# A change to a kernel

A Trainium2 kernel in Tile. Each change is traced through the code before it is run; then its result is given, and at the end why.

## The inputs

From the reference program:

~~~python
D_MODEL = 1024
BATCH = 1
SEQ = 512
DEPTH = 2
GRID_W = 64
CTX_LEN = 256
N_ADA = 9
EPS = 1e-6
NEG_INF = -1e30
ROPE_BASE = 10000.0
D_FF = ((8 * D_MODEL // 3 + 127) // 128) * 128
HEAD_DIM = 64
NA_HEADS = 4
NA_WIN_ROWS = 8
NA_WIN_COLS = 16
NA_QBLOCK_COLS = 16
NA_KBLOCK_COLS = 32
D_A = NA_HEADS * HEAD_DIM
GM_GROUPS = 4
GM_WIDTH = 64
GM_CHUNK = 128
D_B = GM_GROUPS * GM_WIDTH
DA_HEADS = 4
DA_QK_DIM = 64
DA_V_DIM = 2 * DA_QK_DIM
DA_QBLOCK = 128
D_C = DA_HEADS * DA_V_DIM
D_QK_C = DA_HEADS * 2 * DA_QK_DIM
D_MIX = D_A + D_B + D_C
SPLIT_SIZES = (D_A, D_A, D_A, D_B, D_B, D_QK_C, D_QK_C, D_C)
SPLIT_POINTS = (D_A, 2 * D_A, 3 * D_A, 3 * D_A + D_B, 3 * D_A + 2 * D_B,
                3 * D_A + 2 * D_B + D_QK_C, 3 * D_A + 2 * D_B + 2 * D_QK_C)
D_IN = 3 * D_A + 2 * D_B + 2 * D_QK_C + D_C
kernel_name = "hybrid_natten_gmlp_diffattn_dit_block"
_first_inputs = setup_inputs
_narrow_inputs = setup_inputs
~~~

The reference program's inputs, by name, type and shape:

~~~text
x: float32 [1, 512, 1024]
c: float32 [1, 1024]
ctx: float32 [1, 256, 1024]
c_ctx: float32 [1024]
w_ada: float32 [2, 1024, 9216]
b_ada: float32 [2, 9216]
ffn1_w1: float32 [2, 1024, 2816]
ffn1_w3: float32 [2, 1024, 2816]
ffn1_w2: float32 [2, 2816, 1024]
w_in: float32 [2, 1024, 2816]
w_out: float32 [2, 1024, 1024]
na_rpb: float32 [2, 4, 15, 31]
gm_ws: float32 [2, 4, 128, 128]
gm_bs: float32 [2, 4, 128]
gm_norm: float32 [2, 4, 64]
da_lq1: float32 [2, 64]
da_lk1: float32 [2, 64]
da_lq2: float32 [2, 64]
da_lk2: float32 [2, 64]
da_subln: float32 [2, 128]
ffn2_w1: float32 [2, 1024, 2816]
ffn2_w3: float32 [2, 1024, 2816]
ffn2_w2: float32 [2, 2816, 1024]
final_norm: float32 [1024]
~~~

## The kernel

This version passes the check below. Parts that the changes do not touch are left out, as marked.

~~~python
import math
from contextlib import ExitStack
import numpy as np
import concourse.bass as bass
import concourse.tile as tile
from concourse import mybir
from concourse._compat import with_exitstack
from concourse.masks import make_identity
F32 = mybir.dt.float32
F32R = mybir.dt.float32r
AF = mybir.ActivationFunctionType
ALU = mybir.AluOpType
AX = mybir.AxisListType
PSUM = bass.MemoryType.PSUM
DRAM = bass.MemoryType.DRAM
P = 128
D = 1024
NK = D // P
DFF = 2816
NF = DFF // P
LAT = 512
CTX = 256
TOK = LAT + CTX
DEPTH = 2
NH = 4
GRID = 64
EPS = 1e-6
NEG = -1e30
UB = 6
UW = UB * P
AW = 512
NADA = 9 * NK
LEAD = 2 * NK
OFF = {"qa": 0, "ka": 256, "va": 512, "ub": 768, "vb": 1024, "qd": 1280, "kd": 1792, "vd": 2304}
KC0 = [min(max(16 * j - 8, 0), GRID - 32) for j in range(4)]
CL = (0, LAT, 0)
CC = (LAT, CTX, 1)
CLA = (0, 256, 0)
CLB = (256, 256, 0)
GROUPS = [[0, 1]] + [list(range(a, a + 4)) for a in range(2, NF, 4)]
def ffn_steps():
    seq = [("up2", [0, 1])]
    nxt = 2
    for g in GROUPS:
        while nxt <= min(g[-1] + 1, NF - 1):
            seq.append(("up", [nxt]))
            nxt += 1
        seq.append(("down", g))
    return seq
def att_blocks(l):
    c0 = {n: o // P for n, o in OFF.items()}
    seq = []
    for k in range(NK):
        seq += [("win", l, 0, k, c0["va"]), ("win", l, 0, k, c0["va"] + 1)]
        seq += [("win", l, 0, k, c0["qa"]), ("win", l, 0, k, c0["ka"])]
    def nat(name, i):
        return [("win", l, 0, k, c0[name] + 2 * i + j) for k in range(NK) for j in range(2)]
    def col(name, i):
        return [("win", l, 0, k, c0[name] + i) for k in range(NK)]
    seq += nat("vb", 0) + col("ub", 0) + col("ub", 1) + col("qa", 1) + col("ka", 1)
    for h in range(NH):
        if h % 2 == 0:
            seq += nat("vd", h // 2)
        seq += col("kd", h) + col("qd", h)
    for part in (range(0, 4), range(4, NK)):
        for d in range(NK):
            seq += [("wout", l, 0, k, d) for k in part]
    return seq
def stream_order():
    order = []
    for l in range(DEPTH):
        for which in (1, 2):
            for kind, ffs in ffn_steps():
                if kind == "up2":
                    for k in range(NK):
                        for ff in ffs:
                            order += [("w1", l, which, k, ff), ("w3", l, which, k, ff)]
                elif kind == "up":
                    for w in ("w1", "w3"):
                        order += [(w, l, which, k, ffs[0]) for k in range(NK)]
                else:
                    for d in range(NK):
                        order += [("w2", l, which, ff, d) for ff in ffs]
# ... lines 84 to 86 left out
ORDER = stream_order()
POS = {b: i for i, b in enumerate(ORDER)}
NU = -(-len(ORDER) // UB)
class Weights:
    def __init__(self, nc, big, rawp, src):
        self.nc, self.big, self.rawp, self.src = nc, big, rawp, src
        self.raw, self.tiles = {}, {}
        self.dma_at = self.conv_at = self.cur = 0
        self.ahead_by = 4
    def _dma(self, u):
        while self.dma_at <= min(u, NU - 1):
            t = self.rawp.tile([P, UW], F32, name="wraw", tag="raw")
            self.nc.sync.dma_start(out=t, in_=self.src[self.dma_at])
            self.raw[self.dma_at] = t
            self.dma_at += 1
    def _conv(self, u):
        nc = self.nc
        while self.conv_at <= min(u, NU - 1):
            self._dma(self.conv_at + 2)
            raw = self.raw.pop(self.conv_at)
            t = self.big.tile([P, 2, UW], F32R, name="w", tag="T6")
            nc.scalar.activation(t[:, 0], raw, AF.Copy)
            nc.gpsimd.tensor_tensor(t[:, 1], raw, t[:, 0].bitcast(F32), ALU.subtract)
            self.tiles[self.conv_at] = t
            self.conv_at += 1
    def ahead(self, limit=None):
        if self.conv_at <= self.cur + (self.ahead_by if limit is None else limit):
            self._conv(self.conv_at)
    def get(self, key, n=1):
        i = POS[key]
        u, o = divmod(i, UB)
        self.cur = max(self.cur, u)
        self._conv(u)
        t = self.tiles[u]
        return t[:, 0, o * P : (o + n) * P], t[:, 1, o * P : (o + n) * P]
@with_exitstack
def trunk(ctx: ExitStack, tc, a, out):
    nc = tc.nc
    big = ctx.enter_context(tc.tile_pool(name="big", bufs=27))
    rawp = ctx.enter_context(tc.tile_pool(name="rawp", bufs=5))
    tmpp = ctx.enter_context(tc.tile_pool(name="tmpp", bufs=6))
    accp = ctx.enter_context(tc.tile_pool(name="accp", bufs=2))
    cst = ctx.enter_context(tc.tile_pool(name="cst", bufs=1))
    sml = ctx.enter_context(tc.tile_pool(name="sml", bufs=4))
    psA = ctx.enter_context(tc.tile_pool(name="psA", bufs=2, space=PSUM))
    psB = ctx.enter_context(tc.tile_pool(name="psB", bufs=4, space=PSUM))
    drp = ctx.enter_context(tc.tile_pool(name="drp", bufs=1, space=DRAM))
    ctx.enter_context(tc.manual_schedule())
    def t6(shape, dt, name):
        return big.tile(shape, dt, name=name, tag="T6")
    def tmp(n, name="tmp"):
        return tmpp.tile([P, n], F32, name=name, tag="tmp")
    def bank(shape=(P, 512), name="bk"):
        return psB.tile(list(shape), F32, name=name, tag="B")
    def banks(name="bks"):
        return psA.tile([P, 2, 512], F32, name=name, tag="A")
    def small(n, name):
        return sml.tile([P, n], F32, name=name, tag=name)
    def f(ap):
        return ap.bitcast(F32)
    def touch(func):
        nc.scalar.activation(spare, ones[:, 0:1], func)
    def split(hi, lo, src, scale=None):
        if scale is None:
            nc.scalar.activation(hi, src, AF.Copy)
            nc.vector.tensor_tensor(lo, src, f(hi), ALU.subtract)
        else:
            nc.scalar.activation(hi, src, AF.Copy, scale=scale)
            nc.vector.scalar_tensor_tensor(lo, src, scale, f(hi), ALU.mult, ALU.subtract)
    def mm3(o, s, m, first, last):
        nc.tensor.matmul(o, s[0], m[0], start=first, stop=False)
        nc.tensor.matmul(o, s[0], m[1], start=False, stop=False)
        nc.tensor.matmul(o, s[1], m[0], start=False, stop=last)
    def pair(t, cols, rows=slice(None)):
        return t[rows, 0, cols], t[rows, 1, cols]
    ident = cst.tile([P, P], F32, name="ident")
    make_identity(nc, ident)
    ones = cst.tile([P, P], F32, name="ones")
    nc.vector.memset(ones, 1.0)
    spare = cst.tile([P, 1], F32, name="spare")
    mhalf = cst.tile([P, 24], F32, name="mhalf")
    nc.vector.memset(mhalf, -0.5)
    cT = cst.tile([P, NK, 2], F32, name="cT")
    cpad = tmp(NK * 32, "cpad").rearrange("p (k w) -> p k w", w=32)
    nc.vector.memset(cpad, 0.0)
    sel = cst.tile([P, 2], F32, name="sel")
    nc.vector.tensor_reduce(sel, ident.rearrange("p (j w) -> p w j", w=32)[:, 0:2], AX.X, ALU.add)
    cB = cst.tile([P, 2, 2, AW], F32, name="cB")
    part = cst.tile([P, NK, 4], F32, name="part")
    bada = cst.tile([P, DEPTH, 72], F32, name="bada")
    modT = [cst.tile([P, 72, 2], F32, name=f"modT{l}") for l in range(DEPTH)]
    s1 = [cst.tile([P, 3, NK, 2], F32, name=f"s1_{l}") for l in range(DEPTH)]
    gt = [cst.tile([P, 3, NK, 2], F32, name=f"gt_{l}") for l in range(DEPTH)]
    fin = cst.tile([P, NK], F32, name="fin")
    subg = cst.tile([P, DEPTH], F32, name="subg")
    lam = cst.tile([P, DEPTH], F32, name="lam")
    nc.sync.dma_start(out=cT, in_=a["cT"])
    nc.sync.dma_start(out=bada, in_=a["badaT"])
    class Ada:
        def __init__(self):
            self.units = [(l, n) for l in range(DEPTH) for n in range(NADA)][LEAD:]
            self.at = self.dma_at = 0
            self.raw = {}
            self.done = {(0, m) for m in range(2)}
        def fetch(self, u):
            while self.dma_at <= min(u, len(self.units) - 1):
                l, n = self.units[self.dma_at]
                t = t6([P, 3, AW], F32, "araw")
                nc.sync.dma_start(out=t[:, 0:2], in_=a["wadaT"][l, n])
                self.raw[self.dma_at] = t
                self.dma_at += 1
        def unit(self):
            if self.at >= len(self.units):
                return
            l, n = self.units[self.at]
            self.fetch(self.at)
            raw = self.raw.pop(self.at)
            self.at += 1
            for v in range(2):
                for h in range(2):
                    nc.vector.tensor_tensor_reduce(
                        out=raw[:, 2],
                        in0=raw[:, h],
                        in1=cB[:, v, h],
                        op0=ALU.mult,
                        op1=ALU.add,
                        scale=1.0,
                        scalar=0.0,
                        accum_out=part[:, n % NK, 2 * v + h : 2 * v + h + 1],
                    )
            if n % NK == NK - 1:
                m = n // NK
                sums = small(2 * NK, "asum")
                halves = part.rearrange("p c (v h) -> p c v h", h=2)
                s2 = sums.rearrange("p (c v) -> p c v", v=2)
                nc.vector.tensor_tensor(s2, halves[:, :, :, 0], halves[:, :, :, 1], ALU.add)
                self.store(l, NK * m, NK, sums)
                self.done.add((l, m))
        def store(self, l, c0, n, src):
            nc.vector.tensor_tensor(
                modT[l][:, c0 : c0 + n, :],
                src.rearrange("p (c v) -> p c v", v=2),
                bada[:, l, c0 : c0 + n, None].to_broadcast([P, n, 2]),
                ALU.add,
            )
        def need(self, l, m):
            while (l, m) not in self.done:
                self.unit()
            self.derive(l, m, 0, NK)
        def derive(self, l, m, k0, n):
            src = modT[l][:, 8 * m + k0 : 8 * m + k0 + n, :]
            if m % 3 == 1:
                nc.vector.tensor_scalar(s1[l][:, m // 3, k0 : k0 + n], src, 1.0, None, ALU.add)
            elif m % 3 == 2:
                nc.vector.tensor_scalar(gt[l][:, m // 3, k0 : k0 + n], src, 1.0 if m == 5 else 0.5, None, ALU.mult)
    ada = Ada()
    W = Weights(nc, big, rawp, a["wst"])
    X = [None] * 4
    def xs(d, ch):
        return X[d // 2][:, d % 2, ch[0] : ch[0] + ch[1]]
    class Norm:
        def __init__(self, ch):
            self.ch = ch
            self.acc = accp.tile([P, ch[1]], F32, name="acc", tag="acc")
            self.n, self.sq = 0, None
        def add(self, src):
            n = self.ch[1]
            if self.n == 0:
                nc.scalar.activation(self.acc, src, AF.Square)
            else:
                sq = tmp(n, "sq")
                nc.scalar.activation(sq, src, AF.Square)
                self.push()
                self.sq = sq
            self.n += 1
        def push(self):
            if self.sq is not None:
                nc.vector.tensor_tensor(self.acc, self.acc, self.sq, ALU.add)
                self.sq = None
        def root(self, count):
            self.push()
            nt = self.ch[1] // P
            self.bc = ps = bank(name="bc")
            for t in range(nt):
                nc.tensor.matmul(ps[:, t : t + 1], self.acc[:, t * P : (t + 1) * P], ones[:, 0:1], start=True, stop=True)
            self.rs = rstd(ps[:, 0:nt], nt, count)
        def spread(self):
            spread(self.rs, self.ch[1] // P, self.bc)
    def rstd(src, n, count):
        ms = small(24, "ms")
        nc.vector.tensor_scalar(ms[:, 0:n], src, 1.0 / count, EPS, ALU.mult, ALU.add)
        rs = small(24, "rs")
        nc.gpsimd.tensor_tensor(rs[:, 0:n], ms[:, 0:n], mhalf[:, 0:n], ALU.pow)
        return rs
    def diag(rs, n, c0=0):
        dg = tmp(512, "dg")
        nc.vector.tensor_tensor(
            dg[:, 0 : n * P].rearrange("p (t q) -> p t q", q=P),
            ident[:, None, :].to_broadcast([P, n, P]),
            rs[:, c0 : c0 + n, None].to_broadcast([P, n, P]),
            ALU.mult,
        )
        return dg
    def spread(rs, n, ps):
        dg = diag(rs, n)
        nc.tensor.matmul(ps[:, 0 : n * P], ones, dg[:, 0 : n * P], start=True, stop=True)
        return ps
    def norm_gen(nm, xn, l, sub, run=NK):
        c0, n, v = nm.ch
        nm.root(D)
        yield
        nm.spread()
        yield
        sh = [modT[l][:, 24 * sub + k, v : v + 1] for k in range(NK)]
        last = None
        def low(k, val):
            hi, lo = pair(xn[k], slice(c0, c0 + n))
            nc.vector.scalar_tensor_tensor(lo, val, sh[k], f(hi), ALU.add, ALU.subtract)
        for k in range(NK):
            val = tmp(n, "val")
            nc.vector.scalar_tensor_tensor(val, xs(k, nm.ch), s1[l][:, sub, k, v : v + 1], nm.bc[:, 0:n], ALU.mult, ALU.mult)
            nc.scalar.activation(xn[k][:, 0, c0 : c0 + n], val, AF.Identity, bias=sh[k])
            if last is not None:
                low(*last)
                yield
            last = (k, val)
            if k % run == run - 1:
                low(*last)
                last = None
                yield
    def drain(g):
        for _ in g:
            pass
    class Prep:
        def __init__(self, chs, l=None, sub=None):
            self.chs, self.l, self.sub = chs, l, sub
            if l is not None:
                ada.need(l, 3 * sub)
                ada.need(l, 3 * sub + 1)
                self.xn = new_xn()
            self.gens = []
        def start(self, nm):
            nm.push()
            self.gens.append(norm_gen(nm, self.xn, self.l, self.sub))
        def tick(self, seg, step):
            for c, g in enumerate(self.gens):
                n = 0
                if len(self.chs) > 2:
                    n = step in (1, 6) if seg == c + 1 else seg == c + 2
                elif c == 0:
                    n = (0, 1, 0, 0, 1, 1, 1, 1)[step] if seg == 1 else 2
                elif seg == 2:
                    n = (0, 0, 0, 1, 0, 1, 4, 4)[step]
                for _ in range(n):
                    next(g, None)
        def finish(self, c):
            drain(self.gens[c])
    PACE, PACE0 = (0, 1, 1), (2, 1, 1)
    def up_tail(ps1, ps3, n, g, c0):
        s = tmp(n, "silu")
        nc.scalar.activation(s, ps1, AF.Silu)
        nc.vector.tensor_tensor(s, s, ps3, ALU.mult)
        hi, lo = pair(g, slice(c0, c0 + n))
        split(hi, lo, s)
    def up2_gen(l, which, ffs, ch, xn, G):
        c0, n, v = ch
        ps = [banks("up") for _ in ffs]
        touch(AF.Silu)
        for k in range(NK):
            for i, ff in enumerate(ffs):
                for w in range(2):
# ... lines 358 to 369 left out
    def up_gen(l, which, ff, ch, xn, G):
        c0, n, v = ch
        if n > 256:
            ps = banks("up")
        else:
            ps = bank((P, 2, 256), "upc")
        for w in range(2):
            for k in range(NK):
                mm3(
                    ps[:, w, 0:n],
                    W.get((("w1", "w3")[w], l, which, k, ff)),
                    pair(xn[k], slice(c0, c0 + n)),
                    k == 0,
                    k == NK - 1,
                )
                if k % 4 == 3:
                    W.ahead()
                    if w and k == NK - 1:
                        up_tail(ps[:, 0, 0:n], ps[:, 1, 0:n], n, G[ff], c0)
                    yield
    def gate_add(ps, l, sub, d, ch):
        x = xs(d, ch)
        nc.vector.scalar_tensor_tensor(x, ps, gt[l][:, sub, d, ch[2] : ch[2] + 1], x, ALU.mult, ALU.add)
    def down_gen(l, which, ffs, ch, G, nm):
        c0, n, v = ch
        sub = 0 if which == 1 else 2
        for d in range(NK):
            ps = bank(name="dn")
            for i, ff in enumerate(ffs):
                mm3(
                    ps[:, 0:n],
                    W.get(("w2", l, which, ff, d)),
                    pair(G[ff], slice(c0, c0 + n)),
                    i == 0,
                    i == len(ffs) - 1,
                )
            W.ahead()
            gate_add(ps[:, 0:n], l, sub, d, ch)
            if nm is not None:
                nm.add(xs(d, ch))
            yield
    def new_xn():
        return [t6([P, 2, TOK], F32R, "xn") for _ in range(NK)]
    def ffn(l, which, whole, prep, after, per, late=None):
        sub = 0 if which == 1 else 2
        G = {}
        W.ahead_by = 4
        xn, chs = prep.xn, prep.chs
        hooks = NF - 2 + len(GROUPS) - 1
        stop = min(ada.at + (4 if late else 0) + per[0] + (per[1] + per[2]) * hooks, len(ada.units))
        def more(n):
            for _ in range(n):
                if ada.at < stop:
                    ada.unit()
            ada.fetch(min(ada.at + 1, stop - 1))
        for kind, ffs in ffn_steps():
            if kind == "up2":
                for ff in ffs:
                    G[ff] = t6([P, 2, TOK], F32R, "g")
                for c, ch in enumerate(chs):
                    seg = len(chs) + c
                    if c == 0 or late is not None:
                        for step, _ in enumerate(up2_gen(l, which, ffs, ch, xn, G)):
                            if step < NK:
                                prep.tick(seg, step)
                            if c and step % 2:
                                more(1)
                        if c == 0 and late is not None:
                            G[2] = t6([P, 2, TOK], F32R, "g")
                            for step, _ in enumerate(up_gen(l, which, 2, ch, xn, G)):
                                prep.tick(0, step)
                    else:
                        prep.finish(c)
                        for i, ff in enumerate(ffs):
                            for step, _ in enumerate(up_gen(l, which, ff, ch, xn, G)):
                                prep.tick(seg, 4 * i + step)
                if late is not None:
                    late()
                more(per[0])
            elif kind == "up":
                begun = ffs[0] in G
                if not begun:
                    G[ffs[0]] = t6([P, 2, TOK], F32R, "g")
                for ch in whole[1:] if begun else whole:
                    drain(up_gen(l, which, ffs[0], ch, xn, G))
                    more(per[1 if ch is CL else 2])
            elif ffs[-1] < NF - 1:
                if ffs[0] == 0:
                    ada.need(l, 3 * sub + 2)
                for ch in whole:
                    drain(down_gen(l, which, ffs, ch, G, None))
                    more(per[1 if ch is CL else 2])
                for ff in ffs:
                    del G[ff]
            else:
                xn.clear()
                nxt = after()
                for c, ch in enumerate(nxt.chs):
                    nm = Norm(ch)
                    for step, _ in enumerate(down_gen(l, which, ffs, ch, G, nm)):
                        nxt.tick(c, step)
                    nxt.start(nm)
                return nxt
    class Filler:
        def __init__(self):
            self.queue, self.timed, self.done = [], [], set()
            self.cur = None
            self.credit, self.ratio = 0.0, 1.0
        def add(self, tag, gen):
            self.queue.append((tag, gen))
        def step(self):
            for t in list(self.timed):
                t[0] -= 1
# ... lines 483 to 485 left out
            if self.cur is None:
                if not self.queue:
                    return None
                self.cur = self.queue.pop(0)
            cost = next(self.cur[1], None)
            if cost is None:
                self.done.add(self.cur[0])
# ... lines 493 to 495 left out
        def until(self, tag):
            while tag not in self.done:
                self.step()
        def spend(self, cost):
            self.credit += cost * self.ratio
            while self.credit > 0:
                c = self.step()
                if c is None:
                    return
                self.credit -= c
        def later(self, n, fn):
            self.timed.append([n, fn])
        def finish(self):
            while self.step() is not None or self.timed:
                pass
    def attention(l, prep, after):
        xn = prep.xn
        both = l < DEPTH - 1
        W.ahead_by = 2
        lam_init = 0.8 - 0.6 * math.exp(-0.3 * l)
        xsave = drp.tile([4, P, 2, TOK], F32, name=f"xsave{l}")
        msave = drp.tile([4, P, 2, TOK], F32, name=f"msave{l}")
        vsave = drp.tile([LAT, 2, 256], F32, name=f"vsave{l}")
        qch = [CL, CC] if both else [CL]
        ncol = TOK if both else LAT
        F = Filler()
        def save(tile_, i):
            nc.sync.dma_start(out=msave[i, :, :, 0:ncol], in_=f(tile_[:, :, 0:ncol]))
        def cols(ch):
            return slice(ch[0], ch[0] + ch[1])
        def wkey(name, k, i=0):
            return ("win", l, 0, k, OFF[name] // P + i)
        def nat_mm(ps, tt, k, name, i):
            mm3(ps, pair(xn[k], slice(tt * P, (tt + 1) * P)), W.get(wkey(name, k, 2 * i), 2), k == 0, k == NK - 1)
        def col_mm(ps, ch, k, name, i):
            mm3(ps[:, 0 : ch[1]], W.get(wkey(name, k, i)), pair(xn[k], cols(ch)), k == 0, k == NK - 1)
        def nat_gen(name, i, tts, use):
            for tt in tts:
                ps = bank(name="nat")
                for k in range(NK):
                    nat_mm(ps[:, 0:256], tt, k, name, i)
                    if k == 4:
                        W.ahead()
                use(tt, ps[:, 0:256])
                yield 2620
        def col_gen(name, i, chs, use):
            for ch in chs:
                ps = bank(name="tp")
                for k in range(NK):
                    col_mm(ps, ch, k, name, i)
                    if k % 4 == 3:
                        W.ahead()
                        if ch is CL and k == 3:
                            yield 2590
                use(ch, ps[:, 0 : ch[1]])
                yield 2600
        stage = [t6([P, 2, 2, 256], F32R, "vst") for _ in range(2)]
        vac = t6([P, 2, 2, 256], F32R, "vac")
        qa, ka = {}, {}
        mixa, mixb, mixc = {}, {}, {}
        def va_use(tt, ps):
            dst = stage[tt // 2][:, tt % 2] if tt < 4 else vac[:, tt - 4]
            split(dst[:, 0], dst[:, 1], ps)
        def qk_use(t, scale):
            def use(ch, ps):
                c0, n, v = ch
                hi, lo = pair(t, cols(ch))
                if scale is not None and v == 0:
                    q = tmp(n, "qj")
                    r = n // GRID
                    nc.scalar.activation(
# ... lines 567 to 577 left out
        def qk_na(i):
            qa[i], ka[i] = t6([P, 2, TOK], F32R, "qa"), t6([P, 2, TOK], F32R, "ka")
            return qk_use(qa[i], 0.125), qk_use(ka[i], None)
        use_q, use_k = qk_na(0)
        for c, ch in enumerate(prep.chs):
# ... lines 583 to 623 left out
        class NaUnit:
            def __init__(self, th, j, ctxq):
                self.th, self.j, self.ctxq, self.o = th, j, ctxq, None
                self.cost = 1700 if ctxq else 3500
            def prefetch(self):
                if not self.ctxq:
                    self.bias = rawp.tile([P, 3, 256], F32, name="nbias", tag="raw")
                    nc.sync.dma_start(out=self.bias, in_=a["nab"][l, self.th, self.j])
# ... lines 632 to 674 left out
            def s0b(self):
                n = 256 if self.ctxq else 512
                rs = small(2, "nrs")
                nc.vector.reciprocal(rs, self.ss)
                for h in range(2):
                    nc.vector.tensor_scalar(self.p[h][:, 0:n], self.p[h][:, 0:n], rs[:, h : h + 1], None, ALU.mult)
            def s1(self):
                nk = 2 if self.ctxq else 4
                self.pt = [t6([P, 4, 256], F32R, "npt") for _ in range(2)]
                for k0 in range(0, nk, 2):
                    ps = bank((P, 2, 256), "nat")
                    for i in range(2):
                        for h in range(2):
                            nc.tensor.transpose(
                                ps[:, i, h * P : (h + 1) * P], self.p[h][:, (k0 + i) * P : (k0 + i + 1) * P], ident
                            )
                    split(self.pt[0][:, k0 : k0 + 2], self.pt[1][:, k0 : k0 + 2], ps)
                self.p = None
# ... lines 693 to 734 left out
        def vb_use(tt, ps):
            nc.scalar.activation(gv[:, tt], ps, AF.Gelu)
            sq = tmp(256, "gsq")
            nc.scalar.activation(sq, gv[:, tt], AF.Square)
            nc.vector.tensor_reduce(sums[:, 4 * tt : 4 * tt + 4], sq.rearrange("p (g w) -> p g w", w=64), AX.X, ALU.add)
        def ub_use(i):
            def use(ch, ps):
                nc.scalar.activation(gu[:, i, cols(ch)], ps, AF.Gelu)
            return use
        def qk1_gen():
            uq, uk = qk_na(1)
            yield from col_gen("qa", 1, qch, uq)
            yield from col_gen("ka", 1, [CL, CC], uk)
# ... lines 748 to 753 left out
        def load_windows():
            src = vsave.rearrange("(h r c) e d -> h r c (e d)", h=2, c=GRID)
            for j in range(4):
                for half in range(2):
                    i = 2 * j + half
                    for r in range(4):
                        nc.sync.dma_start(
                            out=f(vaw[i // 3][32 * r : 32 * r + 32, i % 3]).rearrange("p e d -> p (e d)"),
                            in_=src[half, r, KC0[j] : KC0[j] + 32],
                        )
        load_windows()
        rs = rstd(sums[:, 0 : 4 * nt], 4 * nt, 64)
# ... lines 766 to 806 left out
        def vd_gen(i):
            vd[i] = [t6([P, 3, 2, 256], F32R, "vd") for _ in range(2)]
            def use(tt, ps):
                dst = vd[i][tt // 3][:, tt % 3]
                split(dst[:, 0], dst[:, 1], ps)
            yield from nat_gen("vd", i, range(6), use)
# ... lines 813 to 826 left out
                def turn():
                    nc.gpsimd.tensor_tensor(sw, sw, rope[:, 1], ALU.mult)
                    nc.vector.tensor_tensor(r, r, rope[:, 0], ALU.mult)
                def add():
                    nc.vector.tensor_tensor(r, r, sw, ALU.add)
                    nc.scalar.activation(hi, r, AF.Copy)
                def low():
                    nc.vector.tensor_tensor(lo, r, f(hi), ALU.subtract)
                    store[h] = t
                    F.done.add(f"{name}{h}")
# ... lines 837 to 845 left out
        def shared_bank(name, of):
            box = {}
            def get(j):
                if of(j) not in box:
                    box[of(j)] = bank((P, 2, 256), name)
                return box[of(j)]
            return get
        units = []
# ... lines 854 to 862 left out
        first.o, units[0] = units[0].o, first
        pts, craw = {}, {}
        class DiffUnit:
            def __init__(self, h, qt, last):
                self.h, self.qt, self.last, self.ctxq = h, qt, last, qt >= 4
                self.n = 256 if self.ctxq else TOK
                self.cost = 1900 if self.ctxq else 3600
            def prefetch(self):
                pass
            def s0(self):
# ... lines 873 to 877 left out
                rows = [slice(0, 64), slice(64, 128)]
                self.e = t6([P, 2, TOK], F32, "e")
                self.ss = small(2, "dss")
                nmx = small(2, "dmx")
                parts = ((0, 0, 0), (0, 1, 1), (1, 0, 2))
                if self.ctxq:
                    ps = banks("sc")
                    for x, y, z in parts:
                        for c in range(2):
                            nc.tensor.matmul(
                                ps[:, c, 0:256], q[rows[c], x, qc], k[rows[c], y, LAT:TOK], start=z == 0, stop=z == 2
                            )
                    nc.vector.tensor_reduce(nmx, ps[:, :, 0:256], AX.X, ALU.max, negate=True)
                    for c in range(2):
                        nc.scalar.activation(
# ... lines 893 to 896 left out
                for x, y, z in parts:
                    for ks in (slice(0, LAT), slice(LAT, TOK)):
                        for c in range(2):
                            nc.tensor.matmul(pss[c][:, ks], q[rows[c], x, qc], k[rows[c], y, ks], start=z == 0, stop=z == 2)
                for c in range(2):
                    nc.vector.tensor_reduce(nmx[:, c : c + 1], pss[c][:, 0:TOK], AX.X, ALU.max, negate=True)
                    nc.scalar.activation(
                        self.e[:, c], pss[c][:, 0:TOK], AF.Exp, bias=nmx[:, c : c + 1], accum_out=self.ss[:, c : c + 1]
                    )
            def s0b(self):
                n = self.n
                rs = small(2, "drs")
                nc.vector.reciprocal(rs, self.ss)
                e0, e1 = self.e[:, 0, 0:n], self.e[:, 1, 0:n]
                nc.vector.tensor_scalar(e1, e1, rs[:, 1:2], lam[:, l : l + 1], ALU.mult, ALU.mult)
                nc.vector.scalar_tensor_tensor(e0, e0, rs[:, 0:1], e1, ALU.mult, ALU.subtract)
            def s1(self):
                key = (self.h, self.qt // 2)
                if key not in pts:
                    pts[key] = [t6([P, 6, 256], F32R, "pt") for _ in range(2)]
                hi, lo = pts[key]
                q0 = (self.qt % 2) * P
                nkt = self.n // P
                for k0 in range(0, nkt, 3):
                    m = min(3, nkt - k0)
                    ps = bank(name="dt")
                    for i in range(m):
                        nc.tensor.transpose(
                            ps[:, i * P : (i + 1) * P], self.e[:, 0, (k0 + i) * P : (k0 + i + 1) * P], ident
                        )
# ... lines 927 to 929 left out
            def s2(self):
# ... lines 931 to 936 left out
                for i, tt in enumerate(kts):
                    v = [vd[h // 2][tt // 3][:, tt % 3, e, (h % 2) * P : (h % 2) * P + P] for e in range(2)]
                    mm3(o[:, 0:256], v, (hi[:, i], lo[:, i]), i == 0, i == len(kts) - 1)
                c0 = (self.qt - 1) * P
                nc.scalar.activation(craw[h][:, c0 : c0 + 256], o[:, 0:256], AF.Copy)
                if self.last:
                    qd.pop(h)
                    kd.pop(h)
                    if h % 2:
                        vd.pop(h // 2)
                    tails.append(sub_norm(h))
        class Lazy(dict):
            def __missing__(self, i):
                self[i] = t6([P, 2, TOK], F32, "craw")
                return self[i]
        crt = Lazy()
        for h in range(NH):
            qts = ([4, 5] if both else []) + list(range(4))
            units += [DiffUnit(h, qt, qt == qts[-1]) for qt in qts]
        def sub_norm(h):
            src = craw.pop(h)
            m = t6([P, 2, TOK], F32R, "mixc")
            parts = [(0, 4)] + ([(4, 2)] if both else [])
            sqs = []
            for t0, n in parts:
                sqs.append(tmp(512, "ssq"))
                nc.scalar.activation(sqs[-1][:, 0 : n * P], src[:, t0 * P : (t0 + n) * P], AF.Square)
            yield
            st = bank(name="sst")
            for (t0, n), sq in zip(parts, sqs):
                for t in range(n):
                    nc.tensor.matmul(st[:, t0 + t : t0 + t + 1], sq[:, t * P : (t + 1) * P], ones[:, 0:1], start=True, stop=True)
            del sqs, sq
            nn = 6 if both else 4
            rs = rstd(st[:, 0:nn], nn, P)
            yield
            for t0, n in parts:
                dg = diag(rs, n, t0)
                yield
                bc = bank(name="sbc")
                nc.tensor.matmul(bc[:, 0 : n * P], ones, dg[:, 0 : n * P], start=True, stop=True)
                c = slice(t0 * P, (t0 + n) * P)
                val = tmp(512, "sval")
                nc.vector.scalar_tensor_tensor(
                    val[:, 0 : n * P], src[:, c], subg[:, l : l + 1], bc[:, 0 : n * P], ALU.mult, ALU.mult
                )
                nc.scalar.activation(m[:, 0, c], val[:, 0 : n * P], AF.Copy)
                yield
                nc.vector.tensor_tensor(m[:, 1, c], val[:, 0 : n * P], f(m[:, 0, c]), ALU.subtract)
                del val, dg
            if h % 2:
                del crt[h // 2]
            mixc[h] = m
        mixes = [None] * NK
        def reload_mixes():
            for i, k in ((0, 2), (1, 3), (2, 0), (3, 1)):
                mixes[k] = t6([P, 2, TOK], F32R, "mix")
                nc.sync.dma_start(out=f(mixes[k][:, :, 0:ncol]), in_=msave[i, :, :, 0:ncol])
            yield 0.0
        def reload_x():
            for k in range(NK):
                xn[k] = None
            for d2 in range(4):
                X[d2] = t6([P, 2, TOK], F32, "x")
                nc.sync.dma_start(out=X[d2], in_=xsave[d2])
            ada.need(l, 5)
            yield 5000.0
        def out_tile(d, ch, part):
            c0, n, v = ch
            ps = bank(name="op")
            for i, k in enumerate(part):
                mm3(ps[:, 0:n], W.get(("wout", l, 0, k, d)), pair(mixes[k], slice(c0, c0 + n)), i == 0, i == len(part) - 1)
            W.ahead()
            gate_add(ps[:, 0:n], l, 1, d, ch)
        def out_gen():
            for d in range(NK):
                for ch in qch:
                    out_tile(d, ch, range(0, 4))
                    yield 2600 if ch is CL else 1310
        F.queue.insert(len(F.queue) - 1, ("mixes", reload_mixes()))
        F.add("x", reload_x())
        F.add("outa", out_gen())
        tails = []
        N = len(units)
        fill = 104000.0 + (21000.0 if both else 0.0)
        F.ratio = 0.86 * fill / sum(u.cost for u in units)
        F.credit = 0.0
        for i in range(N + 2):
            if i + 1 < N:
                units[i + 1].prefetch()
            if i < N:
                units[i].s0()
            cost = units[min(i, N - 1)].cost
            F.spend(cost / 2)
            if 0 <= i - 2:
                units[i - 2].s2()
            F.spend(cost / 2)
            if i < N:
                units[i].s0b()
            if 0 <= i - 1 < N:
                units[i - 1].s1()
            for t in list(tails):
                if next(t, t) is t:
                    tails.remove(t)
        del vaw, vac
        while tails:
            F.step()
            for t in list(tails):
                if next(t, t) is t:
                    tails.remove(t)
        F.finish()
        del rope
        for h in range(NH):
            mixes[4 + h] = mixc[h]
        nxt = after()
        for c, ch in enumerate(nxt.chs):
            nm = Norm(ch)
            for d in range(NK):
                out_tile(d, ch, range(4, NK))
                nm.add(xs(d, ch))
                nxt.tick(c, d)
            nxt.start(nm)
        return nxt
    nc.scalar.activation(cT, cT, AF.Silu)
    nc.vector.tensor_copy(cpad[:, :, 0:2], cT)
    for d2 in range(4):
        X[d2] = t6([P, 2, TOK], F32, "x")
        nc.sync.dma_start(out=X[d2][:, :, 0:LAT], in_=a["xT"][:, 2 * d2 : 2 * d2 + 2, 0:LAT])
    first, rows, lv = {}, {}, []
    def fetch_first(c):
        first[c] = [t6([P, 2, AW], F32, "ada0") for _ in range(4)]
        for i, t in enumerate(first[c]):
            nc.sync.dma_start(out=t, in_=a["wada"][c, 2 * i : 2 * i + 2].rearrange("k p n -> p k n"))
    def first_ada(c):
        ps = bank(name="ada0ps")
        for k in range(NK):
            j = k % 4
            nc.tensor.matmul(
                ps[32 * j : 32 * j + 32],
                cpad[:, k, :],
                first[c][k // 2][:, k % 2],
                start=k < 4,
                stop=k >= 4,
                tile_position=(0, 32 * j),
            )
        del first[c]
        row = tmp(AW, "adarow")
        nc.scalar.activation(row, ps, AF.Copy)
        rows[c] = row
    def first_map(c):
        row = rows.pop(c)
        ps = bank(name="ada0t")
        for i in range(4):
            nc.tensor.matmul(ps[:, 2 * i : 2 * i + 2], row[:, i * P : (i + 1) * P], sel, start=True, stop=True)
        for m in range(2):
            ada.store(0, 8 * m + 2 * c, 2, ps[:, 4 * m : 4 * m + 4])
        ada.derive(0, 1, 2 * c, 2)
    for c in range(3):
        fetch_first(c)
        W._dma(c)
    nL, nC = Norm(CL), Norm(CC)
    for d in range(NK):
        nL.add(xs(d, CL))
    nL.push()
    xn = new_xn()
    gL, gC = norm_gen(nL, xn, 0, 0, 2), norm_gen(nC, xn, 0, 0)
    def begin():
        next(gL)
        next(gL)
        first_ada(0)
        W.ahead()
        fetch_first(3)
        W._dma(3)
        for d2 in range(4):
            nc.sync.dma_start(out=X[d2][:, :, LAT:TOK], in_=a["xT"][:, 2 * d2 : 2 * d2 + 2, LAT:TOK])
        W._dma(4)
        nc.sync.dma_start(out=cB, in_=a["cB"])
        for l in range(DEPTH):
            lv.append(tmp(256, "lv"))
            nc.sync.dma_start(out=lv[l], in_=a["lamv"][l])
        nc.sync.dma_start(out=fin, in_=a["finT"])
        nc.sync.dma_start(out=subg, in_=a["subg"])
        first_map(0)
        next(gL)
        next(gL)
        first_ada(1)
        yield
        for c in range(1, 4):
            first_map(c)
            next(gL)
            next(gL)
            yield
            if c < 3:
                first_ada(c + 1)
                yield
        for d in range(0, NK, 4):
            for e in range(d, d + 4):
                nC.add(xs(e, CC))
            yield
        nC.push()
        nc.scalar.activation(cB, cB, AF.Silu)
        yield
        yield from gC
    class First(Prep):
        def __init__(self):
            super().__init__([CL, CC])
            self.xn = xn
            self.g = begin()
            next(self.g)
        def tick(self, seg, step):
            for _ in range((1, 0, 1, 4)[step] if seg == 0 else 1):
                next(self.g, None)
        def finish(self, c):
            drain(self.g)
    def lambdas():
        for l in range(DEPTH):
            init = 0.8 - 0.6 * math.exp(-0.3 * l)
            dots = small(2, "dots")
            for i in range(2):
                pr = tmp(64, "lpr")
                nc.vector.tensor_tensor(
                    pr, lv[l][:, 128 * i : 128 * i + 64], lv[l][:, 128 * i + 64 : 128 * i + 128], ALU.mult
                )
                nc.vector.tensor_reduce(dots[:, i : i + 1], pr, AX.X, ALU.add)
            nc.scalar.activation(dots, dots, AF.Exp)
            nc.vector.scalar_tensor_tensor(lam[:, l : l + 1], dots[:, 0:1], init, dots[:, 1:2], ALU.add, ALU.subtract)
            nc.vector.tensor_scalar(subg[:, l : l + 1], subg[:, l : l + 1], 1.0 - init, None, ALU.mult)
        lv.clear()
    class Last(Prep):
        def start(self, nm):
            nm.push()
            self.gens.append(self.tail(nm))
        def tail(self, nm):
            c0, n, v = nm.ch
            nm.root(D)
            yield
            nm.spread()
            yield
            for d in range(NK):
                o = tmp(n, "o")
                nc.vector.scalar_tensor_tensor(o, xs(d, nm.ch), fin[:, d : d + 1], nm.bc[:, 0:n], ALU.mult, ALU.mult)
                nc.sync.dma_start(out=out[d * P : (d + 1) * P, c0 : c0 + n], in_=o)
                yield
    full, thirds, halves = [CL, CC], [CLA, CLB, CC], [CLA, CLB]
    prep = First()
    for l in range(DEPTH):
        last = l == DEPTH - 1
        prep = ffn(l, 1, full, prep, lambda: Prep(thirds, l, 1), *((PACE,) if l else (PACE0, lambdas)))
        prep = attention(l, prep, lambda: Prep(halves if last else thirds, l, 2))
        if last:
            prep = ffn(l, 2, [CL], prep, lambda: Last(halves), (0, 0, 0))
            for c in range(2):
                prep.finish(c)
        else:
            prep = ffn(l, 2, full, prep, lambda: Prep(thirds, l + 1, 0), PACE)
def _pack(i):
    f32 = np.float32
# ... lines 1194 to 1202 left out
    tokens = np.concatenate([i["x"][0], i["ctx"][0]], 0)
    xT = tokens.T.reshape(NK, P, TOK).transpose(1, 0, 2)
    cT = np.stack([i["c"][0], i["c_ctx"]], -1).reshape(NK, P, 2).transpose(1, 0, 2)
    lead = np.concatenate([np.r_[256 * c : 256 * c + 256, D + 256 * c : D + 256 * c + 256] for c in range(4)])
    wada = i["w_ada"][0][:, lead].reshape(NK, P, 4, AW).transpose(2, 0, 1, 3)
    wadaT = i["w_ada"].transpose(0, 2, 1).reshape(DEPTH, NADA, P, 2, AW)
    cB = np.broadcast_to(np.stack([i["c"][0], i["c_ctx"]]).reshape(1, 2, 2, AW), (P, 2, 2, AW))
    rows, kh = LAT // GRID, 8
    nab = np.zeros((DEPTH, 2, 4, P, 3, kh * 32), f32)
    r = np.arange(rows)
    dr = np.arange(kh)[None, :] - r[:, None] + 7
    for j in range(4):
# ... lines 1215 to 1220 left out
        b = np.where(inw[None, None, None, :, None, :], b, f32(NEG))
        nab[:, :, j, :, 0:2] = b.reshape(DEPTH, 2, 2, P, kh * 32).transpose(0, 1, 3, 2, 4)
    t = np.arange(LAT)
    fr = (f32(10000.0) ** (-np.arange(16, dtype=f32) / f32(16))).astype(f32)
    ang = np.concatenate([(t // GRID).astype(f32)[:, None] * fr, (t % GRID).astype(f32)[:, None] * fr], -1)
    cos, sin = np.cos(ang).T, np.sin(ang).T
    rope = np.stack([np.tile(cos, (4, 1)), np.concatenate([-sin, sin, -sin, sin], 0)], 1).astype(f32)
    gmn = np.broadcast_to(i["gm_norm"].reshape(DEPTH, 1, 256), (DEPTH, P, 256))
    wsT = i["gm_ws"].transpose(0, 3, 1, 2).reshape(DEPTH, P, 4 * P)
    bsb = np.repeat(i["gm_bs"].reshape(DEPTH, 2, 2, P), 64, axis=2).transpose(0, 2, 1, 3).reshape(DEPTH, P, 2 * P)
    lamv = np.concatenate([i["da_lq1"], i["da_lk1"], i["da_lq2"], i["da_lk2"]], -1)
    lamv = np.broadcast_to(lamv[:, None, :], (DEPTH, P, 256))
    return {
        "wst": wst.reshape(NU, P, UW),
# ... lines 1235 to 1238 left out
        "cB": cB,
        "badaT": i["b_ada"].reshape(DEPTH, 72, P).transpose(2, 0, 1),
        "nab": nab,
        "rope": rope,
# ... lines 1243 to 1249 left out
def kernel(**inputs):
# ... lines 1251 to 1254 left out
    aps = {
        k: nc.dram_tensor(f"in_{k}_dram", v.shape, mybir.dt.from_np(v.dtype), kind="ExternalInput").ap()
        for k, v in arrays.items()
    }
    out = nc.dram_tensor("out_dram", (D, LAT), F32, kind="ExternalOutput").ap()
    with tile.TileContext(nc) as tc:
        trunk(tc, aps, out)
    r = _run(nc, [{f"in_{k}_dram": v for k, v in arrays.items()}], core_ids=[0])
# ... lines 1263 to 1265 left out
~~~

## The check

Each version is built for the chip and then run in the instruction-level simulator with its race detector on. The run must end, and the outputs must be finite and agree with the reference within bounds. A version can fail by a data race, a semaphore race, a deadlock, NaN or inf, wrong values, a read of memory that it has not written, or a refusal by the build. The simulator fills memory that was never written with NaN and refuses most reads of bytes that still belong to an earlier tile. Tile gives a tile its slot at its first write; tiles of one tag take their slots in the order in which the code first writes them, while other ready work may be reordered; a deadlock over slots is found when the kernel is built.

## Change 1, to the kernel above

~~~diff
--- before.py
+++ after.py
@@ -62,7 +62,7 @@
         if h % 2 == 0:
             seq += nat("vd", h // 2)
         seq += col("kd", h) + col("qd", h)
-    for part in (range(0, 4), range(4, NK)):
+    for part in ((2, 3, 0, 1), range(4, NK)):
         for d in range(NK):
             seq += [("wout", l, 0, k, d) for k in part]
     return seq
@@ -270,8 +270,12 @@
             for t in range(nt):
                 nc.tensor.matmul(ps[:, t : t + 1], self.acc[:, t * P : (t + 1) * P], ones[:, 0:1], start=True, stop=True)
             self.rs = rstd(ps[:, 0:nt], nt, count)
+        def diag(self):
+            self.dg = diag(self.rs, self.ch[1] // P)
         def spread(self):
-            spread(self.rs, self.ch[1] // P, self.bc)
+            n = self.ch[1]
+            nc.tensor.matmul(self.bc[:, 0:n], ones, self.dg[:, 0:n], start=True, stop=True)
+            self.dg = None
     def rstd(src, n, count):
         ms = small(24, "ms")
         nc.vector.tensor_scalar(ms[:, 0:n], src, 1.0 / count, EPS, ALU.mult, ALU.add)
@@ -287,13 +291,11 @@
             ALU.mult,
         )
         return dg
-    def spread(rs, n, ps):
-        dg = diag(rs, n)
-        nc.tensor.matmul(ps[:, 0 : n * P], ones, dg[:, 0 : n * P], start=True, stop=True)
-        return ps
     def norm_gen(nm, xn, l, sub, run=NK):
         c0, n, v = nm.ch
         nm.root(D)
+        yield
+        nm.diag()
         yield
         nm.spread()
         yield
@@ -332,11 +334,11 @@
             for c, g in enumerate(self.gens):
                 n = 0
                 if len(self.chs) > 2:
-                    n = step in (1, 6) if seg == c + 1 else seg == c + 2
+                    n = step in (1, 4, 6) if seg == c + 1 else seg == c + 2
                 elif c == 0:
-                    n = (0, 1, 0, 0, 1, 1, 1, 1)[step] if seg == 1 else 2
+                    n = (0, 1, 0, 1, 1, 1, 1, 1)[step] if seg == 1 else 2
                 elif seg == 2:
-                    n = (0, 0, 0, 1, 0, 1, 4, 4)[step]
+                    n = (0, 0, 0, 1, 1, 1, 4, 4)[step]
                 for _ in range(n):
                     next(g, None)
         def finish(self, c):
@@ -416,7 +418,7 @@
         W.ahead_by = 4
         xn, chs = prep.xn, prep.chs
         hooks = NF - 2 + len(GROUPS) - 1
-        stop = min(ada.at + (4 if late else 0) + per[0] + (per[1] + per[2]) * hooks, len(ada.units))
+        stop = min(ada.at + (6 if late else 0) + per[0] + (per[1] + per[2]) * hooks, len(ada.units)) - (1 if late else 0)
         def more(n):
             for _ in range(n):
                 if ada.at < stop:
@@ -435,16 +437,21 @@
                             if c and step % 2:
                                 more(1)
                         if c == 0 and late is not None:
+                            W.ahead_by = 1
                             G[2] = t6([P, 2, TOK], F32R, "g")
                             for step, _ in enumerate(up_gen(l, which, 2, ch, xn, G)):
                                 prep.tick(0, step)
+                                if step % 2 == 0:
+                                    more(1)
                     else:
                         prep.finish(c)
                         for i, ff in enumerate(ffs):
                             for step, _ in enumerate(up_gen(l, which, ff, ch, xn, G)):
                                 prep.tick(seg, 4 * i + step)
+                prep.finish(len(chs) - 1)
                 if late is not None:
                     late()
+                    W.ahead_by = 4
                 more(per[0])
             elif kind == "up":
                 begun = ffs[0] in G
@@ -988,14 +995,18 @@
                 del crt[h // 2]
             mixc[h] = m
         mixes = [None] * NK
+        def reload(i, k):
+            mixes[k] = t6([P, 2, TOK], F32R, "mix")
+            nc.sync.dma_start(out=f(mixes[k][:, :, 0:ncol]), in_=msave[i, :, :, 0:ncol])
         def reload_mixes():
-            for i, k in ((0, 2), (1, 3), (2, 0), (3, 1)):
-                mixes[k] = t6([P, 2, TOK], F32R, "mix")
-                nc.sync.dma_start(out=f(mixes[k][:, :, 0:ncol]), in_=msave[i, :, :, 0:ncol])
+            reload(0, 2)
+            reload(1, 3)
             yield 0.0
         def reload_x():
             for k in range(NK):
                 xn[k] = None
+            reload(2, 0)
+            reload(3, 1)
             for d2 in range(4):
                 X[d2] = t6([P, 2, TOK], F32, "x")
                 nc.sync.dma_start(out=X[d2], in_=xsave[d2])
@@ -1011,7 +1022,7 @@
         def out_gen():
             for d in range(NK):
                 for ch in qch:
-                    out_tile(d, ch, range(0, 4))
+                    out_tile(d, ch, (2, 3, 0, 1))
                     yield 2600 if ch is CL else 1310
         F.queue.insert(len(F.queue) - 1, ("mixes", reload_mixes()))
         F.add("x", reload_x())
@@ -1103,6 +1114,7 @@
     def begin():
         next(gL)
         next(gL)
+        next(gL)
         first_ada(0)
         W.ahead()
         fetch_first(3)
@@ -1111,8 +1123,9 @@
             nc.sync.dma_start(out=X[d2][:, :, LAT:TOK], in_=a["xT"][:, 2 * d2 : 2 * d2 + 2, LAT:TOK])
         W._dma(4)
         nc.sync.dma_start(out=cB, in_=a["cB"])
+        both_lv = rawp.tile([P, DEPTH, 256], F32, name="lv", tag="raw")
         for l in range(DEPTH):
-            lv.append(tmp(256, "lv"))
+            lv.append(both_lv[:, l])
             nc.sync.dma_start(out=lv[l], in_=a["lamv"][l])
         nc.sync.dma_start(out=fin, in_=a["finT"])
         nc.sync.dma_start(out=subg, in_=a["subg"])
@@ -1144,7 +1157,7 @@
             self.g = begin()
             next(self.g)
         def tick(self, seg, step):
-            for _ in range((1, 0, 1, 4)[step] if seg == 0 else 1):
+            for _ in range((1, 1, 1, 4)[step] if seg == 0 else 1):
                 next(self.g, None)
         def finish(self, c):
             drain(self.g)
@@ -1169,6 +1182,8 @@
         def tail(self, nm):
             c0, n, v = nm.ch
             nm.root(D)
+            yield
+            nm.diag()
             yield
             nm.spread()
             yield
~~~

### Trace

1. The hunks in order.
 - `att_blocks`: the first `wout` part is ordered (2,3,0,1).
 - `Norm`: a new `diag` method keeps a `tmp` tile in `self.dg`. `spread` becomes one matmul into `self.bc`. The outer `spread` is gone.
 - `norm_gen`: one more yield.
 - `Prep.tick`: new counts.
 - `ffn`: `stop` changes, `ahead_by` is 1 for a stretch, `more(1)` runs inside the `up_gen` of ff 2, and `prep.finish(len(chs) - 1)` is added.
 - `reload_mixes` loads two mixes and `reload_x` the other two. `out_tile` gets (2,3,0,1).
 - `begin`: a third `next(gL)`, and `lv` becomes a view of one `raw` tile.
 - `First.tick` becomes (1,1,1,4), and `Last.tail` gets the `diag` step.

2. Does the weight order agree on both sides? The stream holds, per d, blocks k=2,3,0,1. `out_gen` calls `W.get(("wout", l, 0, k, d))` with k in 2,3,0,1. The lookup goes through `POS`, built from the same `ORDER`. `start` is `i == 0`, so k=2 opens the group and k=1 closes it. The sum is the same in another order. How `_pack` fills `wst` is partly left out; its shape uses NU, which is unchanged.

3. Does `diag(self.rs, ...)` inside the method find the outer function? A class body's names are not visible inside its methods, so the name resolves to `def diag(rs, n, c0=0)` in `trunk`. For CL, n=4 writes `dg[:, 0:512]`; for 256 columns, n=2 writes 0:256. The matmul reads `self.dg[:, 0:n]` with n = ch[1], exactly the written columns. `ones` and `dg` are F32 in SBUF, the output is at most 512 fp32, one bank. No printed line still calls the removed `spread`.

4. Is every `diag` run before its `spread`? Both generators place it between `root` and `spread`. `begin` does three `next(gL)`: root, diag, spread. After `first_map(0)` two more give k=0 and k=1, as before, since `run=2` yields twice per pair.

5. `gC` against the CC pass. After `__init__`, ticks 1 to 5 are maps and adas, 6 and 7 the `nC.add` calls, 8 the push and the Silu of `cB`. Ticks 9, 10, 11 are root, diag, spread; 12 writes k=0 and k=1 with low 0; 13, 14, 15 write k=2, 3, 4. The CL up2 gives 8 ticks and (1,1,1,4) gives 7, so 15: k=4 high and low 3 exist when CC starts. CC step k comes after k further ticks, so `xn[k]` is always written in time. The total needed is 19 and 23 are given, so `finish` has nothing left to do. Part of `up2_gen` is left out; its printed loop runs k=0 to 7.

6. `Prep.tick`, three chunks: steps 1, 4, 6 give root, diag, spread; the next segment's 8 ticks give all 8 loop yields, ending in `low(7)`. Two chunks: segment 1 gives 7 nexts, i.e. 3 plus 4 loop steps, k up to 4. Segment 2 then gives 2 per step, ahead of up2. The second chunk gets 1+1+1+4+4 = 11, which is 3+8, and `finish(1)` precedes its use.

7. Can the longer-lived `dg` exhaust the six `tmp` slots? At the worst place, chunk three of the down pass, steps 4 to 6, tiles with accesses still ahead are one `val` awaiting `low`, one `dg`, the pending `sq` and the new `sq`: four. The two `lv` tiles have left this tag. No cycle appears.

8. The `raw` tag has 5 slots. Order: raw 0,1,2; `W.ahead()` converts 0; raw 3, 4; then `both_lv`, the sixth. It needs slot 0, whose readers, the ACT copy and the Pool subtract of unit 0, are issued earlier and wait only on earlier loads. Then 4 slots serve the weights. `_conv(u)` needs u, u+1, u+2: three. `_conv(3)` fetches raw 5 after raw 1 and 2 were read. `both_lv` is [P,2,256], 512 words, within UW=768. `both_lv[:, l]` is [P,256], matching `lamv[l]`, and `lambdas()` reads it after both DMAs.

9. Is `cB` ready when `more(1)` first runs, in the CL `up_gen` of ff 2? Its Silu is tick 8, given in up2 step 7, before that generator. `cB`'s DMA is issued within `begin` before the first yield. The vector read comes after the write in code order and gets its wait.

10. Do the earlier `araw` tiles overfill T6 (27)? At that point X has 4, `xn` 8, G0 and G1 2. Up2 covers 32 blocks, units 0 to 5; all are kept for the CC pass. `ahead_by` was 4, so at most units 0 to 9 are converted: 10. That is 24. `W.ahead_by = 1` allows a conversion only if conv_at ≤ cur+1 ≤ 8, while 10 is already past it.
 After step 0, `fetch(2)` leaves araw 1 and 2: 26. After step 2, araw 2 and 3: 26. G2, first written in `up_tail` at the fourth yield, makes 27. The next araw 4 waits on araw 2, whose vector reads are already issued. If up2 had converted fewer than 10, the ceiling of cur+1 gives units 0 to 8, fewer tiles. By this upper count the fit is exact, and it is without a cycle. In the CC pass only araw slots recycle until weight units fall free.

11. `stop`: hooks = 22-2+6-1 = 25, so 6+2+50-1 = 57. The calls are 2 in CL, 4 in CC, 2 from `per[0]`, and 50 less the skipped CL call of ff 2: 57. No prefetched tile is left over. `need(0, 8)` wants 56 units, so it is met. The next ffn reaches 107, above the 72 for `(1, 1)`.

12. `prep.finish(len(chs) - 1)`: with late absent, `finish` for that chunk was already called in the loop, so the drain is empty. In First, by the count of step 5, `begin` is already complete there, so the drain before `lambdas` is empty too.

13. Mixes: the queue runs `mixes`, `x`, `outa`, so mixes 2, 3 and then 0, 1 are loaded before any `out_tile`. Indices (0,2),(1,3),(2,0),(3,1) are kept. Two loads move later, past the last use of `xn`, which lowers the peak. Reads of `msave` only move further behind the saves.

14. Weighing. The riskiest new access is the `araw` DMA in the CL `up_gen` against a T6 pool filled to at most 27 of 27; `W.ahead_by = 1` closes it. Second is `both_lv` taking a raw slot, closed by the conversion of unit 0 before it. The Trainium skill's page on PSUM asks each accumulation group to open with the clearing matmul, and the reordered groups do. No fault is found, so the forecast is a pass; the remaining doubt is the exact slot fit and the partly left out lines.

Verdict before the run: it passes the check (chance of passing: 83 in 100).

### Result

The version passed the check.

## Why change 1 passed

A near version deadlocked:

~~~text
DeadlockException: Deadlock detected!
Tile w_8257 (needed by I-8258, InstActivation from kernel.py::108) is waiting for a slot of tag 'T6' of pool 'big' (bufs=27); all of that tag's slots are held by araw_4570, craw_7100, e_8190, kd_7771, kd_8039, mix_8215, mix_8217, mix_8219, mix_8221, mixc_7642, pt_8177, pt_8178, qd_7948, rope_6148, vd_7373, vd_7374, w_7998, w_8055, w_8240, xn_4631, xn_4632, xn_4633, xn_4634, xn_4635, xn_4636, xn_4637, xn_4638.
If the tiles on a line above must be live at the same time, raise bufs= for their tag or give some of them another tag.
  line 1271, in kernel: with tile.TileContext(nc) as tc:
~~~

From that version to this one:

~~~diff
--- before.py
+++ after.py
@@ -63,5 +63,5 @@
             seq += nat("vd", h // 2)
         seq += col("kd", h) + col("qd", h)
-    for part in (range(0, 4), range(4, NK)):
+    for part in ((2, 3, 0, 1), range(4, NK)):
         for d in range(NK):
             seq += [("wout", l, 0, k, d) for k in part]
@@ -419,5 +419,5 @@
         xn, chs = prep.xn, prep.chs
         hooks = NF - 2 + len(GROUPS) - 1
-        stop = min(ada.at + (6 if late else 0) + per[0] + (per[1] + per[2]) * hooks, len(ada.units))
+        stop = min(ada.at + (6 if late else 0) + per[0] + (per[1] + per[2]) * hooks, len(ada.units)) - (1 if late else 0)
         def more(n):
             for _ in range(n):
@@ -996,12 +996,16 @@
             mixc[h] = m
         mixes = [None] * NK
+        def reload(i, k):
+            mixes[k] = t6([P, 2, TOK], F32R, "mix")
+            nc.sync.dma_start(out=f(mixes[k][:, :, 0:ncol]), in_=msave[i, :, :, 0:ncol])
         def reload_mixes():
-            for i, k in ((0, 2), (1, 3), (2, 0), (3, 1)):
-                mixes[k] = t6([P, 2, TOK], F32R, "mix")
-                nc.sync.dma_start(out=f(mixes[k][:, :, 0:ncol]), in_=msave[i, :, :, 0:ncol])
+            reload(0, 2)
+            reload(1, 3)
             yield 0.0
         def reload_x():
             for k in range(NK):
                 xn[k] = None
+            reload(2, 0)
+            reload(3, 1)
             for d2 in range(4):
                 X[d2] = t6([P, 2, TOK], F32, "x")
@@ -1019,5 +1023,5 @@
             for d in range(NK):
                 for ch in qch:
-                    out_tile(d, ch, range(0, 4))
+                    out_tile(d, ch, (2, 3, 0, 1))
                     yield 2600 if ch is CL else 1310
         F.queue.insert(len(F.queue) - 1, ("mixes", reload_mixes()))
~~~

The tight place is the T6 tag, with 27 slots, while the last queued projection of `attention` is still to run. `F.queue.insert(len(F.queue) - 1, ("mixes", reload_mixes()))` puts the mix loads before that generator. All eight `xn` tiles are therefore still live, and the generator's own weight tiles must find slots beside them.

The near version's message shows this state. The holders are eight xn, four mix, three w, two each of kd, pt and vd, and one each of araw, craw, e, mixc, qd and rope: 27. The copy I-8258 needs w_8257. Likely, the xn slots cannot come free before projections that need such a weight tile.

Two edits cut the holders. `reload_mixes` now loads only mixes 2 and 3. `reload(2, 0)` and `reload(3, 1)` run in `reload_x`, after `xn[k] = None`. In `ffn`, the near `stop` was 6+2+50 = 58, while all the calls of `more` in that `ffn` ask for 57 units (2 in CL, 4 in CC, 2 from `per[0]`, and 49). `ada.fetch(min(ada.at + 1, stop - 1))` thus left unit 57 loaded and unused, likely araw_4570. The `- (1 if late else 0)` makes `stop` 57, so nothing is left over.

Together that is three slots fewer. Whether either edit alone suffices is not run. The deciding rule, that a tile waits when every slot of its tag is held, comes from the message.

On a chip. No chip run of this version is shown, and a pass in the simulator leaves that open.

The trace in hindsight. The forecast was right. Steps 11 and 13 touch the deciding places: no prefetched tile left over, and two mix loads moved past the last use of `xn`. Neither counts the attention holders, and step 14 ranks the ffn fit at 27 first instead.

Step 6 is false: "segment 1 gives 7 nexts, i.e. 3 plus 4 loop steps, k up to 4". The counts (0,1,0,1,1,1,1,1) sum to 6, so 3 plus 3, high parts up to k=3; that still leads up2.

Step 13 is false: "the queue runs `mixes`, `x`, `outa`". The insert leaves the last projection between `mixes` and `x`.

Step 5 rested partly on the left-out lines of `up2_gen`. The result settles the doubt over the slot fit.

To carry over. When reload tiles share a tag with operands that a queued projection still reads, count that tag's holders at that projection, including any prefetched tile whose consumer comes in a later phase.
